# A change to a kernel

A Trainium2 kernel in raw Bass. Each change is traced through the code before it is run; then its result is given, and at the end why.

## The inputs

From the reference program:

~~~python
D_MODEL = 1024
BATCH = 1
SEQ = 256
DEPTH = 2
N_EVEN = (DEPTH + 1) // 2
N_ODD = DEPTH // 2
CHUNK = 64
CONV_K = 4
LN_EPS = 1e-5
NORM_EPS = 1e-6
RET_H = 4
RET_DK = D_MODEL // 8
RET_DV = D_MODEL // 4
ROPE_BASE = 10000.0
ML_H = 4
ML_DK = D_MODEL // 8
ML_DV = D_MODEL // 4
GLA_H = 4
GLA_DK = D_MODEL // 8
GLA_DV = D_MODEL // 4
GLA_RANK = 16
GLA_TAU = 16.0
SSD_HEADDIM = 64
SSD_DINNER = D_MODEL
SSD_H = SSD_DINNER // SSD_HEADDIM
SSD_GROUPS = 4
SSD_HPG = SSD_H // SSD_GROUPS
SSD_N = 128
N_EXPERTS = 16
N_EXPERT_GROUPS = 4
EXPERTS_PER_GROUP = N_EXPERTS // N_EXPERT_GROUPS
TOP_K = 2
GROUP_SCORE_TOPK = 2
D_FF = D_MODEL // 2
DEEPNORM_ALPHA = (2.0 * DEPTH) ** 0.25
DEEPNORM_BETA = (8.0 * DEPTH) ** -0.25
RET_SPLITS = (RET_H * RET_DK, RET_H * RET_DK, RET_H * RET_DV, RET_H * RET_DV)
ML_SPLITS = (ML_H * ML_DK, ML_H * ML_DK, ML_H * ML_DV, ML_H * ML_DV, ML_H, ML_H)
P_AB = sum(RET_SPLITS) + sum(ML_SPLITS)
MIX_AB = RET_H * RET_DV + ML_H * ML_DV
~~~

The reference program's inputs, by name, type and shape:

~~~text
x: float32 [1, 256, 1024]
positions: int32 [1, 256]
w_in_ab: float32 [1, 1024, 6152]
ret_norm_g: float32 [1, 1024]
ml_conv_w: float32 [1, 4, 1024]
ml_conv_b: float32 [1, 1024]
ml_b_i: float32 [1, 4]
ml_b_f: float32 [1, 4]
ml_norm_g: float32 [1, 1024]
w_out_ab: float32 [1, 2048, 1024]
w_in_cd: float32 [1, 1024, 6176]
gla_w_alpha: float32 [1, 16, 512]
gla_b_alpha: float32 [1, 512]
gla_norm_g: float32 [1, 1024]
ssd_conv_w: float32 [1, 4, 2048]
ssd_conv_b: float32 [1, 2048]
ssd_dt_bias: float32 [1, 16]
ssd_a_log: float32 [1, 16]
ssd_d: float32 [1, 16]
ssd_norm_g: float32 [1, 1024]
w_out_cd: float32 [1, 2048, 1024]
w_router: float32 [1024, 16]
b_router: float32 [16]
moe_w_gate: float32 [2, 16, 1024, 512]
moe_w_up: float32 [2, 16, 1024, 512]
moe_w_down: float32 [2, 16, 512, 1024]
ln_mix_g: float32 [2, 1024]
ln_mix_b: float32 [2, 1024]
ln_ffn_g: float32 [2, 1024]
ln_ffn_b: float32 [2, 1024]
~~~

## The kernel

This version passes the check below. Parts that the changes do not touch are left out, as marked.

~~~python
from contextlib import ExitStack
import numpy as np
import concourse.bass as bass
from concourse import mybir
F32 = mybir.dt.float32
I32 = mybir.dt.int32
ALU = mybir.AluOpType
ACT = mybir.ActivationFunctionType
AX = mybir.AxisListType
P = 128
SEQ = 256
TB = SEQ // P
D = 1024
KC = D // P
UNIT = 512
HEADS = 4
DK = 128
DV = 256
FF = 512
EXPERTS = 16
GROUPS = 4
PER_GROUP = EXPERTS // GROUPS
SSD_HEADS = 16
SSD_HD = 64
GLA_RANK = 16
MIX = 2048
CAUSAL = SEQ + P
# ... lines 28 to 49 left out
C_ID, C_CAP, C_MASK, C_DIST = 0, 128, 128 + CAUSAL, 128 + 2 * CAUSAL
# ... lines 51 to 54 left out
C_ALL = C_RES + P
# ... lines 56 to 64 left out
    half = np.arange(P) % (DK // 2)
# ... lines 66 to 86 left out
ROWS_CD = dict(norm=0, conv_w=16, conv_b=80, b_alpha=96, n=100)
def build(nc, a, out):
    with ExitStack() as ctx:
        def sb(name, shape, dt=F32):
            return ctx.enter_context(nc.sbuf_tensor(name, shape, dt))
        def sem(name):
            return ctx.enter_context(nc.semaphore(name))
        ctx.enter_context(nc.allow_non_contiguous_dma(reason="a few small parameter loads"))
        bank = [ctx.enter_context(nc.psum_tensor(f"bank{i}", [P, 512], F32)) for i in range(8)]
        ring = sb("ring", [P, RING, KC * UNIT])
        consts = sb("consts", [P, C_ALL])
        h = sb("h", [P, TB, D])
        hT = sb("hT", [P, KC, SEQ])
        feat = sb("feat", [P, 24, SEQ])
        tok = sb("tok", [P, 4, TB, D])
        yT = sb("yT", [P, MIX // P, SEQ])
# ... lines 103 to 105 left out
        cols_cd = sb("cols_cd", [P, ROWS_CD["n"]])
# ... lines 107 to 109 left out
        w_router = sb("w_router", [P, KC, EXPERTS])
        b_router = sb("b_router", [P, EXPERTS])
        ln_cols = sb("ln_cols", [P, 2, 2, KC])
        w_logit = sb("w_logit", [P, KC, SLOTS])
        logit_fix = sb("logit_fix", [P, 2, 2, EXPERTS])
        edge = sb("edge", [P, 2, HEADS])
        hits = sb("hits", [P, TB, 25])
# ... lines 117 to 123 stand in the diff
        gate_col = sb("gate_col", [P, 2, TB, 16])
        stat = sb("stat", [P, 8, 6])
        mv = sb("mv", [P, TB, 2])
        rstd = sb("rstd", [P, TB])
        rec = sb("rec", [P, TB])
        eps = sb("eps", [P, 2])
        route = sb("route", [P, 8, TB, EXPERTS])
# ... lines 131 to 136 left out
        cap = consts[:, C_CAP:C_CAP + CAUSAL]
# ... lines 138 to 141 left out
        all_ones = cmask[:, P:2 * P]
        trig = yT[:, 0:4, :].rearrange("p a t -> p (a t)").rearrange("p (a n) -> p a n", n=512)
        pos_i = yT[:, 4, :].bitcast(I32)
        pos_f = yT[:, 5, :]
        angle = yT[:, 6, :]
        turns = yT[:, 7:9, :]
        rot = yT[:, 10:14, :].rearrange("p a t -> p (a t)").rearrange("p (a n) -> p a n", n=512)
        bcum = yT[:, 8:12, :]
# ... lines 150 to 158 stand in the diff
        sil = flat(feat[:, 8:10, :])
        hid = flat(feat[:, 10:12, :])
        hid_t = flat(feat[:, 12:14, :]).rearrange("p (k n) -> p k n", n=P)
        ye = feat[:, 14:22, :].rearrange("p (t a) n -> p t (a n)", t=TB)
        selw = feat[:, 22, :].rearrange("p (t n) -> p t n", t=TB)
        selw_t = feat[:, 23, :].rearrange("p (t n) -> p t n", t=TB)
        sel = tok[:, 1, 0, :].rearrange("p (t e n) -> p t e n", t=TB, n=SLOTS)
# ... lines 166 to 180 left out
        ready = [sem(f"bank{i}_ready") for i in range(8)]
        stored = [sem(f"bank{i}_stored") for i in range(8)]
# ... lines 183 to 195 left out
        h_ready = sem("h_ready")
# ... lines 197 to 199 left out
        dec_arg = sem("dec_arg")
        dec_done = sem("dec_done")
        dec_used = sem("dec_used")
        prob_ready = sem("prob_ready")
# ... lines 204 to 208 left out
        gate_ok = sem("gate_ok")
        var_ready = sem("var_ready")
        rstd_ready = sem("rstd_ready")
        y_done = sem("y_done")
        kscale = sem("kscale")
        kexp = sem("kexp")
        kused = sem("kused")
# ... lines 216 to 221 stand in the diff
        rank_in = sem("rank_in")
        load_ready = sem("load_ready")
        class More:
            def __init__(self, layer):
# ... lines 226 to 231 left out
                self.slots = sem(f"more{layer}_slots")
                self.done = sem(f"more{layer}_done")
# ... lines 234 to 238 left out
            def claim(self, eng, i, b, k):
                if k:
                    eng.wait_ge(self.stored[b], i * MORE_USES[b] + k)
        uses = [0] * 8
        plan = {}
        def job(name, *banks):
            plan[name] = {b: uses[b] for b in banks}
            for b in banks:
                uses[b] += 1
        flip = [0]
        mores = [More(layer) for layer in range(2)]
        def pair_job(name):
            job(name, *((0, 1), (2, 3))[flip[0] % 2])
            flip[0] += 1
# ... lines 253 to 294 left out
        for hd in range(2):
            job(f"s_ret{hd}", 4 + hd % 2)
        pair_job("ab6")
        for hd in range(2):
            job(f"y_ret{hd}", 6 + hd % 2)
        for hd in range(2, 4):
            job(f"s_ret{hd}", 4 + hd % 2)
        pair_job("ab7")
        for hd in range(2, 4):
# ... lines 304 to 308 left out
        for hd in range(2):
            job(f"s_ml{hd}", 4 + hd % 2)
        pair_job("ab10")
        for hd in range(2):
            job(f"y_ml{hd}", 6 + hd % 2)
        for hd in range(2, 4):
            job(f"s_ml{hd}", 4 + hd % 2)
        pair_job("ab11")
        for hd in range(2, 4):
# ... lines 318 to 330 left out
        for n in range(2, 6):
            pair_job(f"cd{n}")
        for hd in range(2):
            job(f"s_gla{hd}", 4 + hd % 2)
        pair_job("cd6")
# ... lines 336 to 359 stand in the diff
        def wait_ready(eng, name, b):
            eng.wait_ge(ready[b], plan[name][b] + 1)
        def wait_stored(eng, name, b):
            eng.wait_ge(stored[b], plan[name][b] + 1)
        def unit_no(layer, n):
# ... lines 365 to 371 stand in the diff
                name = ("ab", "cd")[layer] + str(u)
                b = max(plan[name])
                return ready[b], plan[name][b] + 1
            if u < LAYER_UNITS - 1:
# ... lines 376 to 389 left out
        par_list = [
# ... lines 391 to 405 left out
            (tail_cd[:, :, GLA_RANK:],
             a["w_in_cd"][0, :, CD_TAIL_DT:CD_TAIL_DT + SSD_HEADS].rearrange("(k p) n -> p k n", p=P)),
            (w_alpha[:, :], a["gla_w_alpha"][0]),
            (w_router[:, :, :], a["w_router"].rearrange("(p k) n -> p k n", p=P)),
            (b_router[:, :], a["b_router"].rearrange("(o n) -> o n", o=1).to_broadcast([P, EXPERTS])),
            (ln_cols[:, :, 0, :], a["ln_mix_g"].rearrange("l (p k) -> p l k", p=P)),
            (ln_cols[:, :, 1, :], a["ln_mix_b"].rearrange("l (p k) -> p l k", p=P)),
            (ml_bias[:, 0:1], a["ml_b_i"].rearrange("o n -> n o")),
# ... lines 414 to 420 stand in the diff
        @block.sync
        def _(sp):
            def load(par, count):
                for dst, src in par:
                    sp.dma_start(dst, src).then_inc(count, 16)
            load(par_list[0:1], par_in)
            for b in range(TB):
                sp.dma_start(h[:, b, :], a["x"][0, b * P:(b + 1) * P, :]).then_inc(x_in, 16)
            load(par_list[1:PAR_FIRST], par_in)
            def stream(n, dst, src):
                if n >= RING:
                    sp.wait_ge(*freed(n - RING))
                half = dst.shape[1] // 2
                sp.dma_start(dst[:, 0:half, :], src[:, 0:half, :]).then_inc(ring_full[n % RING], 16)
                sp.dma_start(dst[:, half:, :], src[:, half:, :]).then_inc(ring_rest[n % RING], 16)
            def slot(n, k):
                return ring[:, n % RING, :].rearrange("p (k n) -> p k n", k=k)
            for layer, (units, w_out) in enumerate(((AB_UNITS, "w_out_ab"), (CD_UNITS, "w_out_cd"))):
# ... lines 439 to 453 left out
                def stream_two(n, k, src, half):
                    rows = slice(half * k // 2, (half + 1) * k // 2)
                    for e in range(2):
                        sp.wait_ge(*freed(n + e - RING, half))
                        sp.dma_start(slot(n + e, k)[:, rows, :], src[e][:, rows, :]) \
                            .then_inc((ring_full, ring_rest)[half][(n + e) % RING], 16)
                def stream_pair(i):
                    for j, (src, _, k) in list(enumerate(pair))[0::2]:
                        if i == PAIRS - 1 and j == 4:
                            for c in range(k):
                                for e in range(2):
                                    n = n0 + 6 * i + j + e
                                    sp.wait_ge(*freed(n - RING))
                                    sp.dma_start(slot(n, k)[:, c, :], src[layer, 2 * i + e, :, c, :]) \
                                        .then_inc(last_in[c], 16)
                        elif i != EARLY_PAIR or j >= EARLY:
                            for half in range(2):
                                stream_two(n0 + 6 * i + j, k, src[layer, 2 * i:2 * i + 2], half)
                def fetch_early(j, half):
                    unit = src_of_early[j]
# ... lines 474 to 494 stand in the diff
                fetch_early(0, 1)
                for i in range(1, PAIRS - 1):
                    stream_pair(i)
                sp.wait_ge(load_ready, layer + 1)
                load = sp.value_load(load_i[0:1, 0:1], min_val=0, max_val=P)
                with sp.If(load > SLOTS):
                    at = n0 + 6 * (PAIRS - 2)
                    for j in range(6):
                        sp.wait_ge(ring_full[(at + j) % RING], landed(at + j))
                        sp.wait_ge(ring_rest[(at + j) % RING], landed(at + j))
                    more = mores[layer]
                    with sp.Fori(0, PASSES - 1) as p:
                        with sp.Fori(0, QUADS) as i:
                            for half in range(2):
                                sp.wait_ge(more.slots, p * PAIRS + i * 2 + (half + 1))
# ... lines 510 to 513 left out
                    sp.wait_ge(more.slots, (PASSES - 1) * PAIRS + 1)
# ... lines 515 to 518 left out
            for b in range(TB):
                for q in range(2):
                    cols = slice(q * 512, (q + 1) * 512)
                    sp.wait_ge(row_ready, 2 * b + q + 1)
                    sp.dma_start(out[0, b * P:(b + 1) * P, cols], h[:, b, cols]).then_inc(out_done, 16)
            sp.wait_ge(out_done, 32 * TB)
        @block.gpsimd
        def _(pool):
            lns = [("ln_mix_g", "ln_mix_b", 0), ("ln_ffn_g", "ln_ffn_b", 0),
                   ("ln_mix_g", "ln_mix_b", 1), ("ln_ffn_g", "ln_ffn_b", 1)]
# ... lines 529 to 536 stand in the diff
        def _(pe):
            def claim(name, b):
                if plan[name][b]:
                    pe.wait_ge(stored[b], plan[name][b])
            def mm(o, l, r, start=True, stop=True):
                return nc.tensor.matmul(o, l, r, start=start, stop=stop)
# ... lines 543 to 555 left out
                for j in range(2):
                    for b in plan[f"{tag}{j}"]:
                        wait_stored(pe, f"{tag}{j}", b)
            def unit_in(n):
# ... lines 560 to 569 stand in the diff
                            if m == 0 and k == KC // 2:
                                rest_in(n)
                            last = mm(bank[b][:, (m % 2) * SEQ:(m % 2 + 1) * SEQ], columns(w, k, m), hT[:, k, :],
                                      k == 0, k == KC - 1)
                    last.then_inc(ready[b], 1)
            def token_unit(name, n, ts=range(TB), ks=range(KC)):
                unit_in(n)
                w = ring[:, n % RING, :].rearrange("p (k n) -> p k n", k=KC)
                for t in ts:
                    b = list(plan[name])[t]
                    for k in ks:
                        if k == 0:
                            claim(name, b)
                        if t == 0 and k == KC // 2:
                            rest_in(n)
                        last = mm(bank[b][:, :], hT[:, k, t * P:(t + 1) * P], w[:, k, :], k == 0, k == KC - 1)
                        if k == KC - 1:
                            last.then_inc(ready[b], 1)
            plain = lambda w, k, m: w[:, k, m * P:(m + 1) * P]
            pairs = lambda w, k, m: w[:, k, (m // 2) * SEQ + m % 2:(m // 2 + 1) * SEQ:2]
            def weights_out(layer, u, t, ks=range(4), halves=range(2), done=False):
# ... lines 591 to 607 left out
            def y_turn(layer, n):
                name = f"yturn{layer}_{n}"
                if layer and n < 2:
                    wait_stored(pe, "y_gla3", first_of("y_gla3"))
                else:
                    pe.wait_ge(y_done, 8 * layer + (4, 4, 2 + 4 * (1 - layer), 4 + 4 * (1 - layer))[n])
                src = tok[:, 1 if n < 2 else 3, :, :]
                for q, b in enumerate(plan[name]):
                    claim(name, b)
                    for k in range(2):
                        c = (4 * n + 2 * q + k) % 8
                        for t in range(TB):
                            last = nc.tensor.transpose(bank[b][:, k * SEQ + t * P:k * SEQ + (t + 1) * P],
                                                       src[:, t, c * P:(c + 1) * P], ident)
                    last.then_inc(ready[b], 1)
            def values(name, b, n_prob, v, start_cols=0, width=DV, n_heads=1, den=None, tell=True, slots=None):
                for t in range(TB):
                    for j in range(t + 1):
                        lhs = slots[:, t * P:(t + 1) * P] if j == 0 else slots[:, SEQ:SEQ + P]
                        last = mm(bank[b][:, t * DV + start_cols:t * DV + start_cols + width], lhs, v(j),
                                  j == 0, j == t)
                return last
# ... lines 630 to 703 left out
            def y_ret(hd):
# ... lines 705 to 711 left out
                values("", b, 0, lambda j: tok[:, 0, j, hd * DV:(hd + 1) * DV],
                       slots=prob[:, hd % 2, :]).then_inc(ready[b], 1)
# ... lines 714 to 721 left out
            def y_ml(hd):
# ... lines 723 to 729 left out
                slots = prob[:, hd % 2, :]
# ... lines 731 to 761 left out
            def turned(layer, parts):
                for n in parts:
                    for b in plan[f"yturn{layer}_{n}"]:
                        wait_stored(pe, f"yturn{layer}_{n}", b)
# ... lines 766 to 854 left out
            def experts(layer):
# ... lines 856 to 913 left out
                for i in range(QUADS):
# ... lines 915 to 923 left out
                    for pair in range(2):
                        at = 2 * i + pair
                        rows = lambda k, e: slots_of(xg[i % 2][:, k, :], pair, e)
# ... lines 927 to 965 left out
            def more_experts(layer, it, i):
# ... lines 967 to 984 left out
                for pair in range(2):
                    rows = lambda k, e: slots_of(xg[0][:, k, :], pair, e)
# ... lines 987 to 1003 left out
                    nc.tensor.matmul(bank[4][:, 0:1], zero_row, consts[0:1, 0:1], start=False, stop=False,
                                     skip_group_check=True).then_inc(w.slots, 1)
# ... lines 1006 to 1011 left out
            def overflow(layer, pending):
# ... lines 1013 to 1016 left out
                with pe.If(load > SLOTS):
                    pending()
                    nc.tensor.matmul(bank[4][:, 0:1], zero_row, consts[0:1, 0:1], start=False, stop=False,
                                     skip_group_check=True).then_inc(more.slots, 1)
# ... lines 1021 to 1059 left out
            pe.wait_ge(gate_ok, 2)
# ... lines 1061 to 1077 left out
            def y_gla(hd):
                b = first_of(f"y_gla{hd}")
                claim(f"y_gla{hd}", b)
                wait_stored(pe, f"s_gla{hd}", first_of(f"s_gla{hd}"))
                if hd == 0:
                    for u in (2, 3):
                        for bb in plan[f"cd{u}"]:
                            wait_stored(pe, f"cd{u}", bb)
                values("", b, 0, lambda j: tok[:, 0, j, hd * DV:(hd + 1) * DV],
                       slots=prob[:, hd % 2, :]).then_inc(ready[b], 1)
# ... lines 1088 to 1092 left out
            token_unit("cd4", unit_no(1, 4), (0,))
            y_gla(1)
            token_unit("cd4", unit_no(1, 4), (1,))
            s_gla(2)
            token_unit("cd5", unit_no(1, 5), (0,))
            s_gla(3)
# ... lines 1099 to 1112 stand in the diff
                for q, b in enumerate(plan[f"xs_turn{n}"]):
                    claim(f"xs_turn{n}", b)
                    t, c0 = n // 2, 4 * (n % 2) + 2 * q
                    for c in range(2):
# ... lines 1117 to 1165 stand in the diff
            turn_z(1, 0)
            weights_out(1, 3, 1, ks=(0, 1), halves=(0,))
            router(1, 0)
            weights_out(1, 3, 1, ks=(2, 3), halves=(0,))
            logits(1, 0)
            weights_out(1, 2, 1, halves=(1,), done=True)
# ... lines 1172 to 1177 left out
        def _(act):
            steps = [0]
            roots = [0]
            def step(ins):
                ins.then_inc(act_step, 1)
                steps[0] += 1
            def settle():
                act.wait_ge(act_step, steps[0])
            def fn(o, i, f, **kw):
                return nc.scalar.activation(o, i, f, **kw)
# ... lines 1188 to 1194 left out
            def token_unit(name, f, ts=range(TB)):
                i, half = tok_sets[name]
                for t in ts:
                    b = list(plan[name])[t]
                    wait_ready(act, name, b)
                    fn(tok[:, i, t, half * 512:(half + 1) * 512], bank[b][:, :], f).then_inc(stored[b], 1)
            def root(e, src, t=None):
                roots[0] += 1
                if not t:
                    act.preload_act_table_set("natural_log_exp_and_others")
                act.wait_ge(var_ready, roots[0])
                r = slice(0, TB) if t is None else slice(t, t + 1)
                step(fn(rstd[:, r], src[:, r], ACT.Ln, bias=eps[:, e:e + 1]))
                settle()
                fn(rstd[:, r], rstd[:, r], ACT.Exp, scale=-0.5).then_inc(rstd_ready, 1)
            def y_turns(layer, cols, parts):
                for n in parts:
                    b = list(plan[f"yturn{layer}_{n}"])[1]
                    wait_ready(act, f"yturn{layer}_{n}", b)
                    for k in range(2):
                        c = 4 * n + 2 + k
                        ins = fn(yT[:, c, :], bank[b][:, k * SEQ:(k + 1) * SEQ], ACT.Copy, scale=cols[:, c:c + 1])
                        step(ins) if k == 0 else ins.then_inc(stored[b], 1)
            def conv_unit(name, first, cols, w0, b0, tile0, n_done):
                for m in range(4):
                    b = list(plan[name])[m // 2]
                    wait_ready(act, name, b)
                    fn(feat[:, first + m, :], bank[b][:, (m % 2) * SEQ:(m % 2 + 1) * SEQ], ACT.Identity,
                       scale=cols[:, w0 + tile0 + m:w0 + tile0 + m + 1],
                       bias=cols[:, b0 + tile0 + m:b0 + tile0 + m + 1]).then_inc(conv_first, 1)
# ... lines 1225 to 1232 left out
            fn(trig[:, 0, 0:SEQ], turns[:, 0, :], ACT.Sin).then_inc(trig_done, 1)
            fn(trig[:, 0, SEQ:512], turns[:, 1, :], ACT.Sin).then_inc(trig_done, 1)
# ... lines 1235 to 1291 left out
            def moe(layer):
# ... lines 1293 to 1334 left out
                for i in range(QUADS):
# ... lines 1336 to 1341 left out
                    for pair in range(2):
                        wait_ready(act, f"gate{layer}_{i}{pair}", 2)
                        fn(sil, bank[2][:, :], ACT.Silu).then_inc(stored[2], 1)
                        wait_ready(act, f"hid{layer}_{i}{pair}", 0)
                        fn(flat(hid_t), bank[0][:, :], ACT.Copy).then_inc(stored[0], 1)
# ... lines 1347 to 1354 left out
            for t in range(TB):
                b = list(plan[f"ffn_turn{t}"])[1]
                wait_ready(act, f"ffn_turn{t}", b)
                for k in range(4):
                    g, c = ROWS_AB["ln_g"] + 4 + k, ROWS_AB["ln_b"] + 4 + k
                    ins = fn(hT[:, 4 + k, t * P:(t + 1) * P], bank[b][:, k * P:(k + 1) * P], ACT.Identity,
                             scale=cols_ab[:, g:g + 1], bias=cols_ab[:, c:c + 1])
# ... lines 1362 to 1368 left out
            fn(ssd_par[:, 1:2], ssd_par[:, 1:2], ACT.Exp).then_inc(gate_b, 1)
# ... lines 1370 to 1372 left out
            fn(flat(gtmp), flat(gtmp), ACT.Ln, bias=1.0).then_inc(gate_b, 1)
            def gla_head(hd):
                act.wait_ge(dec_arg, hd + 1)
                fn(dec[:, hd, 0:SEQ], dec[:, hd, 0:SEQ], ACT.Exp, scale=1.0 / GLA_TAU).then_inc(dec_done, 1)
                fn(dec[:, hd, SEQ:], bcum[:, hd, P:], ACT.Exp, scale=1.0 / GLA_TAU,
                   bias=edge[:, 1, hd:hd + 1]).then_inc(kexp, 1)
                fn(k_far[:, hd % 2, :], bcum[:, hd, 0:P], ACT.Exp, scale=-1.0 / GLA_TAU,
                   bias=edge[:, 0, hd:hd + 1]).then_inc(kexp, 1)
                if hd:
                    wait_ready(act, f"s_gla{hd - 1}", first_of(f"s_gla{hd - 1}"))
                for i in range(SEQ // GLA_BLOCK):
                    s, k = i // 4 * P, 8 * hd + i
                    fn(k_blocks[:, i, :], bcum[:, hd, s:s + P], ACT.Exp, scale=-1.0 / GLA_TAU,
                       bias=gate_col[:, 0, :, :].rearrange("p a b -> p (a b)")[:, k:k + 1]).then_inc(kexp, 1)
# ... lines 1387 to 1393 left out
            token_unit("cd4", ACT.Silu)
            root(1, mv[:, :, 1])
            root(1, mv[:, :, 1])
            gla_head(3)
            token_unit("cd5", ACT.Silu)
            root(1, mv[:, :, 1])
# ... lines 1400 to 1421 stand in the diff
            V = nc.vector
            steps = [0]
            roots = [0]
            lns = [0]
            def step(ins):
                ins.then_inc(dve_step, 1)
                steps[0] += 1
            def settle():
                dve.wait_ge(dve_step, steps[0])
            def link(ins):
                step(ins)
                settle()
# ... lines 1434 to 1474 left out
            def rotate(name, first):
                for q, b in enumerate(plan[name]):
# ... lines 1477 to 1486 left out
                    V.tensor_tensor(feat[:, first + 2 * q:first + 2 * q + 2, :], two(rot[:, 0, :]),
                                    two(rot[:, 1, :]), ALU.add).then_inc(rot_ready, 1)
# ... lines 1489 to 1513 left out
            def logit_weights(layer):
                wide = lambda x: x.rearrange("p (k o) -> p k o", o=1).to_broadcast([P, KC, EXPERTS])
# ... lines 1516 to 1527 left out
            def decay_args(name, heads, buf, n0):
                for q, b in enumerate(plan[name]):
                    wait_ready(dve, name, b)
                    for r in (2 * q, 2 * q + 1):
                        for j in range(2):
                            ins = V.scalar_tensor_tensor(
                                out=buf(r)[:, j * SEQ:j * SEQ + SEQ - j * P],
                                in0=bank[b][:, (r % 2) * SEQ + j * P:(r % 2 + 1) * SEQ],
                                scalar=heads(r, j), in1=cap[:, j * SEQ:j * SEQ + SEQ - j * P],
                                op0=ALU.add, op1=ALU.min)
                            if j == 0:
                                step(ins)
                            else:
                                ins.then_inc(stored[b] if r % 2 else dec_arg, 1)
# ... lines 1542 to 1561 left out
            def wait_root():
                roots[0] += 1
                dve.wait_ge(rstd_ready, roots[0])
                dve.wait_ge(var_ready, roots[0])
            def decayed(s_name, b, n_prob, scale, factor, n_dec):
                wait_ready(dve, s_name, b)
                dve.wait_ge(dec_done, n_dec) if n_dec else None
                return V.scalar_tensor_tensor(out=prob[:, n_prob % 2, :], in0=bank[b][:, 0:CAUSAL], scalar=scale,
                                              in1=factor, op0=ALU.mult, op1=ALU.mult)
# ... lines 1571 to 1596 left out
            def taps(name, first, cols, w0, n_tiles, tile0, n_done):
                for m in range(4):
                    b = list(plan[name])[m // 2]
                    dve.wait_ge(conv_first, n_done + m + 1)
                    for back in (1, 2, 3):
                        o = feat[:, first + m, back:SEQ]
                        c = w0 + (3 - back) * n_tiles + tile0 + m
                        ins = V.scalar_tensor_tensor(
                            out=o, in0=bank[b][:, (m % 2) * SEQ:(m % 2 + 1) * SEQ - back],
                            scalar=cols[:, c:c + 1], in1=o, op0=ALU.mult, op1=ALU.add)
                        link(ins) if back < 3 else ins.then_inc(conv_sum, 1)
# ... lines 1608 to 1613 left out
            def y_turns(layer, cols, parts):
                for n in parts:
                    b = list(plan[f"yturn{layer}_{n}"])[0]
                    wait_ready(dve, f"yturn{layer}_{n}", b)
                    for k in range(2):
                        c = 4 * n + k
                        ins = V.tensor_scalar(yT[:, c, :], bank[b][:, k * SEQ:(k + 1) * SEQ], cols[:, c:c + 1], None,
                                              ALU.mult)
                        step(ins) if k == 0 else ins.then_inc(stored[b], 1)
# ... lines 1623 to 1913 left out
            def gla_head(hd):
                blocks = lambda x: x.rearrange("p (i c) -> p i c", c=GLA_BLOCK)
                V.tensor_tensor(blocks(dec[:, hd, 0:SEQ]), blocks(bcum[:, hd, :]),
                                bcum[:, hd, GLA_MID::GLA_BLOCK].rearrange("p (i o) -> p i o", o=1)
                                .to_broadcast([P, SEQ // GLA_BLOCK, GLA_BLOCK]), ALU.subtract).then_inc(dec_arg, 1)
# ... lines 1919 to 1922 left out
                dve.wait_ge(dec_done, 8 + hd + 1)
# ... lines 1924 to 1931 left out
            def p_gla(hd):
                b = first_of(f"s_gla{hd}")
                if hd > 1:
                    wait_ready(dve, f"y_gla{hd - 2}", first_of(f"y_gla{hd - 2}"))
                decayed(f"s_gla{hd}", b, hd, QK_SCALE, cmask, 0).then_inc(stored[b], 1)
            def square_mean(src):
                for t in range(TB):
                    link(V.bn_stats(stat[:, t, :], src(t)))
                    link(V.bn_aggr(mv[:, t, :], stat[:, t, :]))
                link(V.tensor_tensor(mv[:, :, 0], mv[:, :, 0], mv[:, :, 0], ALU.mult))
                V.tensor_tensor(mv[:, :, 1], mv[:, :, 1], mv[:, :, 0], ALU.add).then_inc(var_ready, 1)
            def y_gla(hd):
# ... lines 1944 to 1948 left out
                for bb in plan["cd4" if hd < 2 else "cd5"]:
                    wait_stored(dve, "cd4" if hd < 2 else "cd5", bb)
                for t in range(TB):
# ... lines 1952 to 1954 left out
                    ins.then_inc(stored[b], 1) if t else step(ins)
            cw = ROWS_CD["conv_w"]
# ... lines 1957 to 1964 left out
            gla_head(3)
            p_gla(3)
            y_gla(2)
# ... lines 1968 to 1975 stand in the diff
                    wait_ready(dve, f"xs_turn{n}", b)
                    t, c0 = n // 2, 4 * (n % 2) + 2 * q
                    heads = lambda x: x.rearrange("p (n d) -> p n d", d=SSD_HD)
# ... lines 1979 to 2021 stand in the diff
                wait_root()
                for q in range(2):
                    b, cols = 4 + 2 * t + q, slice(q * 512, (q + 1) * 512)
                    V.scalar_tensor_tensor(out=h[:, t, cols], in0=bank[b][:, :], scalar=mv[:, t, 0:1],
                                           in1=lnp[:, 0, cols], op0=ALU.subtract, op1=ALU.mult).then_inc(stored[b], 1)
                for q in range(2):
                    cols = slice(q * 512, (q + 1) * 512)
                    wait_stored(dve, "ffn1", 4 + 2 * t + q)
                    V.scalar_tensor_tensor(out=h[:, t, cols], in0=h[:, t, cols], scalar=rstd[:, t:t + 1],
                                           in1=lnp[:, 1, cols], op0=ALU.mult, op1=ALU.add).then_inc(row_ready, 1)
# ... lines 2032 to 2052 left out
~~~

## The check

Each version is built for the chip and then run in the instruction-level simulator with its race detector on. The run must end, and the outputs must be finite and agree with the reference within bounds. A version can fail by a data race, a semaphore race, a deadlock, NaN or inf, wrong values, a read of memory that it has not written, or a refusal by the build. The simulator fills memory that was never written with NaN and refuses most reads of bytes that still belong to an earlier tile.

## Change 1, to the kernel above

~~~diff
--- before.py
+++ after.py
@@ -117,7 +117,7 @@
         low = sb("low", [P, TB])
         ml_bias = sb("ml_bias", [HEADS, 2])
         ssd_par = sb("ssd_par", [SSD_HEADS, 2])
-        ssd_d = sb("ssd_d", [P, SSD_HEADS])
+        ssd_d = sb("ssd_d", [P, KC])
         prob = sb("prob", [P, 2, CAUSAL])
         gate_row = sb("gate_row", [16, 5, SEQ])
         ones_col = sb("ones_col", [P, 1])
@@ -150,9 +150,15 @@
         gtmp = yT[:, 12:16, :]
         k_blocks = gtmp.rearrange("p a t -> p (a t)").rearrange("p (i s) -> p i s", s=P)
         k_far = yT[:, 6, :].rearrange("p (h s) -> p h s", s=P)
-        xdt = yT[:, 8:16, :].rearrange("p a t -> p (a t)").rearrange("p (b n) -> p b n", b=TB)
+        xdt = tok[:, 0, :, :]
         dec = yT[:, 0:6, :].rearrange("p a t -> p (a t)").rearrange("p (r n) -> p r n", n=CAUSAL)
-        ssd_dec = feat[:, 0:6, :].rearrange("p a t -> p (a t)").rearrange("p (r n) -> p r n", n=CAUSAL)
+        by_head = lambda x: x.rearrange("p a t -> p (a t)").rearrange("p (r n) -> p r n", n=CAUSAL)
+        ssd_dec = (by_head(feat[:, 0:6, :]), tok[:, 1, :, :].rearrange("p a t -> p (a t)")[:, 0:4 * CAUSAL]
+                   .rearrange("p (r n) -> p r n", n=CAUSAL))
+        inv_rms = feat[:, 6:8, :]
+        cum_rows = tok[:, 2, :, :].rearrange("p a t -> p (a t)").rearrange("p (r n) -> p r n", n=SEQ)
+        z_rows = tok[:, 3, :, :].rearrange("p a t -> p (a t)").rearrange("p (r n) -> p r n", n=SEQ)
+        cum_out = nc.dram_tensor("cum_out", (SSD_HEADS, SEQ), F32, kind="Internal").ap()
         mlexp = feat[:, 16:22, :].rearrange("p a t -> p (a t)").rearrange("p (r n) -> p r n", n=CAUSAL)
         flat = lambda x: x.rearrange("p a t -> p (a t)")
         xg = (feat[:, 0:8, :], hT)
@@ -216,6 +222,13 @@
         r_exp = sem("r_exp")
         r_arg = sem("r_arg")
         fix_in = sem("fix_in")
+        cum_stored = sem("cum_stored")
+        cum_in = sem("cum_in")
+        cum_used = sem("cum_used")
+        sq_arg = sem("sq_arg")
+        sq_ready = sem("sq_ready")
+        rms_ready = sem("rms_ready")
+        y_cols = sem("y_cols")
         fix_ready = sem("fix_ready")
         sel_ready = sem("sel_ready")
         selw_ready = sem("selw_ready")
@@ -336,24 +349,23 @@
         for hd in range(2):
             job(f"y_gla{hd}", 6 + hd % 2)
         pair_job("cd7")
+        pair_job("yturn1_0")
+        pair_job("yturn1_1")
         for hd in range(2, 4):
             job(f"s_gla{hd}", 4 + hd % 2)
         pair_job("cd8")
         for hd in range(2, 4):
             job(f"y_gla{hd}", 6 + hd % 2)
+        for n in range(4):
+            job(f"xs_turn{n}", 4 + 2 * (n % 2), 5 + 2 * (n % 2))
         for n in range(9, 12):
             pair_job(f"cd{n}")
-        pair_job("yturn1_0")
-        pair_job("yturn1_1")
-        for n in range(4):
-            pair_job(f"xs_turn{n}")
         job("mix1", 0, 1, 2, 3)
         for g in range(GROUPS):
-            job(f"cum{g}", 4, 5)
-            job(f"s_ssd{g}", 6)
-            job(f"y_ssd{g}", 7)
-        job("yturn1_2", 4, 5)
-        job("yturn1_3", 6, 7)
+            job(f"s_ssd{g}", 4 + g % 2)
+            job(f"y_ssd{g}", 6 + g % 2)
+        for g in range(GROUPS):
+            job(f"sq_ssd{g}", 4 + g % 2)
         moe_jobs(1)
         def first_of(name):
             return min(plan[name])
@@ -365,7 +377,7 @@
             return layer * (LAYER_UNITS + MOE_UNITS) + n
         tok_sets = {"ab2": (0, 0), "ab3": (0, 1), "ab4": (1, 0), "ab5": (1, 1), "ab8": (2, 0), "ab9": (2, 1),
                     "ab10": (3, 0), "ab11": (3, 1), "cd2": (0, 0), "cd3": (0, 1), "cd4": (1, 0), "cd5": (1, 1),
-                    "cd10": (3, 0), "cd11": (3, 1)}
+                    }
         def freed(n, half=1):
             layer, u = divmod(n, LAYER_UNITS + MOE_UNITS)
             if u < 12:
@@ -414,7 +426,8 @@
             (ml_bias[:, 1:2], a["ml_b_f"].rearrange("o n -> n o")),
             (ssd_par[:, 0:1], a["ssd_dt_bias"].rearrange("o n -> n o")),
             (ssd_par[:, 1:2], a["ssd_a_log"].rearrange("o n -> n o")),
-            (ssd_d[:, :], a["ssd_d"].to_broadcast([P, SSD_HEADS])),
+            (ssd_d[0:SSD_HD, :], a["ssd_d"][:, 0::2].to_broadcast([SSD_HD, KC])),
+            (ssd_d[SSD_HD:, :], a["ssd_d"][:, 1::2].to_broadcast([SSD_HD, KC])),
         ]
         PAR_FIRST = 13
         block = ctx.enter_context(nc.Block())
@@ -474,21 +487,20 @@
                     sp.dma_start(early[j][half], unit[:, half * (KC // 2):(half + 1) * (KC // 2), :]) \
                         .then_inc(early_in, 16)
                 src_of_early = [gate[layer, 2 * EARLY_PAIR + e] for e in range(EARLY)]
-                y_last, turn_last = ("y_ret3", "y_gla3")[layer], f"yturn{layer}_3"
+                y_last = ("y_ret3", "y_ssd3")[layer]
                 for half in range(2):
                     stream_two(n0, KC, gate[layer, 0:2], half)
                 sp.wait_ge(ready[first_of(y_last)], plan[y_last][first_of(y_last)] + 1)
                 fetch_early(1, 0)
                 if layer == 0:
-                    sp.wait_ge(ready[max(plan[turn_last])], plan[turn_last][max(plan[turn_last])] + 1)
-                    fetch_early(1, 1)
+                    sp.wait_ge(ready[max(plan["yturn0_3"])], plan["yturn0_3"][max(plan["yturn0_3"])] + 1)
+                else:
+                    sp.wait_ge(sq_arg, KC)
+                fetch_early(1, 1)
                 for half in range(2):
                     stream_two(n0 + 2, KC, up[layer, 0:2], half)
                 sp.wait_ge(out_used, layer * (OUT_UNITS - 1) + 2)
                 fetch_early(0, 0)
-                if layer == 1:
-                    sp.wait_ge(ready[max(plan[turn_last])], plan[turn_last][max(plan[turn_last])] + 1)
-                    fetch_early(1, 1)
                 for half in range(2):
                     stream_two(n0 + 4, FF // P, down[layer, 0:2], half)
                 sp.wait_ge(ready[3], plan[f"mix{layer}"][3] + 1)
@@ -529,8 +541,20 @@
             for n, (g, b, l) in enumerate(lns):
                 if n % 2:
                     pool.wait_ge(h_ready, TB * n)
+                elif n == 0:
+                    pool.wait_ge(y_done, 8)
                 else:
-                    pool.wait_ge(y_done, (8, 0, 12)[n])
+                    pool.wait_ge(gate_ok, 2)
+                    pool.dma_start(cum_out, gate_row[0:SSD_HEADS, 3, :]).then_inc(cum_stored, 16)
+                    pool.wait_ge(cum_stored, 16)
+                    pool.wait_ge(h_ready, 2 * TB)
+                    for half in range(2):
+                        if half:
+                            pool.wait_ge(cum_used, 1)
+                        rows = cum_out[half * KC:(half + 1) * KC, :].rearrange("(o h) t -> o (h t)", o=1)
+                        pool.dma_start(cum_rows.rearrange("p r n -> p (r n)"), rows.to_broadcast([P, KC * SEQ])) \
+                            .then_inc(cum_in, 16)
+                    pool.wait_ge(cum_used, 2)
                 pool.dma_start(lnp[:, 0, :], a[g][l:l + 1, :].to_broadcast([P, D])).then_inc(ln_in, 16)
                 pool.dma_start(lnp[:, 1, :], a[b][l:l + 1, :].to_broadcast([P, D])).then_inc(ln_in, 16)
         @block.tensor
@@ -560,10 +584,11 @@
                 pe.wait_ge(ring_full[n % RING], landed(n))
             def rest_in(n):
                 pe.wait_ge(ring_rest[n % RING], landed(n))
-            def feature_unit(name, n, columns):
+            def feature_unit(name, n, columns, qs=range(2)):
                 unit_in(n)
                 w = ring[:, n % RING, :].rearrange("p (k n) -> p k n", k=KC)
-                for q, b in enumerate(plan[name]):
+                for q in qs:
+                    b = list(plan[name])[q]
                     claim(name, b)
                     for m in (2 * q, 2 * q + 1):
                         for k in range(KC):
@@ -1099,14 +1124,12 @@
             y_gla(2)
             token_unit("cd5", unit_no(1, 5), (1,))
             y_gla(3)
-            for u in range(6, 9):
-                feature_unit(f"cd{u}", unit_no(1, u), plain)
-            feature_unit("cd9", unit_no(1, 9), plain)
-            for u in (10, 11):
-                token_unit(f"cd{u}", unit_no(1, u))
+            feature_unit("cd6", unit_no(1, 6), plain)
+            feature_unit("cd7", unit_no(1, 7), plain)
             y_turn(1, 0)
             y_turn(1, 1)
-            for u in range(6, 10):
+            feature_unit("cd8", unit_no(1, 8), plain)
+            for u in (6, 7):
                 for bb in plan[f"cd{u}"]:
                     wait_stored(pe, f"cd{u}", bb)
             for n in range(4):
@@ -1117,49 +1140,67 @@
                         last = nc.tensor.transpose(bank[b][:, c * P:(c + 1) * P],
                                                    feat[:, 8 + c0 + c, t * P:(t + 1) * P], ident)
                     last.then_inc(ready[b], 1)
-            for g in range(GROUPS):
-                for q, b in enumerate(plan[f"cum{g}"]):
-                    claim(f"cum{g}", b)
-                    for r in (2 * q, 2 * q + 1):
-                        hd = 4 * g + r
-                        last = mm(bank[b][:, (r % 2) * SEQ:(r % 2 + 1) * SEQ],
-                                  consts[0:16, C_ID + hd:C_ID + hd + 1].to_broadcast([16, P]),
-                                  gate_row[0:16, 3, :])
-                    last.then_inc(ready[b], 1)
+            feature_unit("cd9", unit_no(1, 9), plain)
+            def s_ssd(g):
                 b = first_of(f"s_ssd{g}")
                 claim(f"s_ssd{g}", b)
+                if g == 0:
+                    for u in (8, 9):
+                        for bb in plan[f"cd{u}"]:
+                            wait_stored(pe, f"cd{u}", bb)
                 score_group(b, feat[:, 16 + g, :], feat[:, 20 + g, :], full).then_inc(ready[b], 1)
-                if g == 1:
-                    turned(1, (0, 1))
-                if g == 1:
-                    weights_out(1, 0, 0)
-                elif g == 2:
-                    weights_out(1, 1, 0)
-                elif g == 3:
-                    weights_out(1, 0, 1, done=True)
+            def y_ssd(g):
                 b = first_of(f"y_ssd{g}")
                 claim(f"y_ssd{g}", b)
                 if g == 0:
                     for n in range(4):
                         for bb in plan[f"xs_turn{n}"]:
                             wait_stored(pe, f"xs_turn{n}", bb)
-                for r in range(4):
-                    hd = 4 * g + r
-                    if r < 3:
-                        pe.wait_ge(prob_ready, HEADS + 3 * g + r + 1)
+                for c in range(2):
+                    if c == 0:
+                        pe.wait_ge(prob_ready, HEADS + g + 1)
                     else:
                         wait_stored(pe, f"s_ssd{g}", first_of(f"s_ssd{g}"))
-                    last = values("", b, 0, lambda j: xdt[:, j, hd * SSD_HD:(hd + 1) * SSD_HD],
-                                  start_cols=r * SSD_HD, width=SSD_HD, slots=prob[:, hd % 2, :])
-                    if r < 3:
-                        last.then_inc(kused, 1)
+                    for j in range(2):
+                        for e in range(2):
+                            hd = 4 * g + 2 * c + e
+                            probs = ssd_dec[g % 2][:, 2 * c + e, j * SEQ:j * SEQ + SEQ - j * P]
+                            last = nc.tensor.matmul(
+                                bank[b][e * SSD_HD:(e + 1) * SSD_HD, c * SEQ + j * P:(c + 1) * SEQ],
+                                xdt[:, j, hd * SSD_HD:(hd + 1) * SSD_HD], probs, start=j == 0, stop=j == 1,
+                                skip_group_check=True)
                 last.then_inc(ready[b], 1)
-            y_turn(1, 2)
+            def sq_ssd(g):
+                b = first_of(f"sq_ssd{g}")
+                claim(f"sq_ssd{g}", b)
+                pe.wait_ge(sq_ready, 2 * g + 2)
+                for c in range(2):
+                    last = mm(bank[b][:, 0:SEQ], all_ones, yT[:, KC + 2 * g + c, :], c == 0, c == 1)
+                last.then_inc(ready[b], 1)
+            feature_unit("cd10", unit_no(1, 10), plain, (0,))
+            s_ssd(0)
+            s_ssd(1)
+            feature_unit("cd10", unit_no(1, 10), plain, (1,))
+            y_ssd(0)
+            feature_unit("cd11", unit_no(1, 11), plain, (0,))
+            y_ssd(1)
+            s_ssd(2)
+            s_ssd(3)
+            feature_unit("cd11", unit_no(1, 11), plain, (1,))
+            turned(1, (0, 1))
+            weights_out(1, 0, 0)
+            y_ssd(2)
+            weights_out(1, 1, 0)
+            y_ssd(3)
+            sq_ssd(0)
+            sq_ssd(1)
+            weights_out(1, 0, 1, done=True)
+            sq_ssd(2)
+            sq_ssd(3)
             weights_out(1, 1, 1, done=True)
-            y_turn(1, 3)
-            turned(1, (2,))
+            pe.wait_ge(y_cols, 4)
             weights_out(1, 2, 0)
-            turned(1, (3,))
+            pe.wait_ge(y_cols, 8)
             for half in range(2):
                 weights_out(1, 3, 0, halves=(half,))
             weights_out(1, 2, 1, halves=(0,))
@@ -1400,22 +1441,45 @@
             root(1, mv[:, :, 1])
             conv_unit("cd6", 8, cols_cd, ROWS_CD["conv_w"] + 48, ROWS_CD["conv_b"], 0, 8)
             conv_unit("cd7", 12, cols_cd, ROWS_CD["conv_w"] + 48, ROWS_CD["conv_b"], 4, 12)
+            y_turns(1, cols_cd, (0, 1))
+            def ssd_exps(g):
+                for r in range(4):
+                    act.wait_ge(dec_arg, HEADS + 4 * g + r + 1)
+                    fn(ssd_dec[g % 2][:, r, :], ssd_dec[g % 2][:, r, :], ACT.Exp).then_inc(dec_done, 1)
+            def z_unit(name, first):
+                for q, b in enumerate(plan[name]):
+                    wait_ready(act, name, b)
+                    fn(z_rows[:, first + 2 * q:first + 2 * q + 2, :].rearrange("p r n -> p (r n)"), bank[b][:, :],
+                       ACT.Silu).then_inc(stored[b], 1)
+            def squares(g):
+                for c in range(2):
+                    act.wait_ge(sq_arg, 2 * g + c + 1)
+                    fn(yT[:, KC + 2 * g + c, :], feat[:, KC + 2 * g + c, :], ACT.Square).then_inc(sq_ready, 1)
+            def norm_rows(g):
+                b = first_of(f"sq_ssd{g}")
+                if g > 1:
+                    act.wait_ge(y_cols, 2 * (g - 1))
+                wait_ready(act, f"sq_ssd{g}", b)
+                fn(inv_rms[:, g % 2, :], bank[b][:, 0:SEQ], ACT.Ln, scale=1.0 / (2 * P), bias=eps[:, 1:2]) \
+                    .then_inc(stored[b], 1)
+                wait_stored(act, f"sq_ssd{g}", b)
+                fn(inv_rms[:, g % 2, :], inv_rms[:, g % 2, :], ACT.Exp, scale=-0.5).then_inc(rms_ready, 1)
             conv_unit("cd8", 16, cols_cd, ROWS_CD["conv_w"] + 48, ROWS_CD["conv_b"], 8, 16)
+            ssd_exps(0)
             conv_unit("cd9", 20, cols_cd, ROWS_CD["conv_w"] + 48, ROWS_CD["conv_b"], 12, 20)
-            for u in (10, 11):
-                token_unit(f"cd{u}", ACT.Silu)
-            y_turns(1, cols_cd, (0, 1))
-            act.preload_act_table_set("natural_log_exp_and_others")
-            for g in range(GROUPS):
-                for r in range(4):
-                    if r % 2:
-                        b = list(plan[f"cum{g}"])[r // 2]
-                        wait_stored(act, f"cum{g}", b)
-                    else:
-                        act.wait_ge(dec_arg, HEADS + 2 * g + r // 2 + 1)
-                    fn(ssd_dec[:, r, :], ssd_dec[:, r, :], ACT.Exp).then_inc(dec_done, 1)
-                root(1, mv[:, :, 1])
-            y_turns(1, cols_cd, (2, 3))
+            ssd_exps(1)
+            z_unit("cd10", 0)
+            z_unit("cd11", 4)
+            squares(0)
+            squares(1)
+            ssd_exps(2)
+            ssd_exps(3)
+            norm_rows(0)
+            norm_rows(1)
+            squares(2)
+            squares(3)
+            norm_rows(2)
+            norm_rows(3)
             moe(1)
         @block.vector
         def _(dve):
@@ -1968,8 +2032,6 @@
             y_gla(3)
             taps("cd6", 8, cols_cd, cw, 16, 0, 8)
             taps("cd7", 12, cols_cd, cw, 16, 4, 12)
-            taps("cd8", 16, cols_cd, cw, 16, 8, 16)
-            taps("cd9", 20, cols_cd, cw, 16, 12, 20)
             y_turns(1, cols_cd, (0, 1))
             for n in range(4):
                 for q, b in enumerate(plan[f"xs_turn{n}"]):
@@ -1979,43 +2041,68 @@
                     nh = 2 * P // SSD_HD
                     h0 = c0 * P // SSD_HD
                     wide = lambda x: x.rearrange("p (n o) -> p n o", o=1).to_broadcast([P, nh, SSD_HD])
-                    link(V.tensor_tensor(heads(tok[:, 2, t, c0 * P:(c0 + 2) * P]), heads(bank[b][:, 0:2 * P]),
-                                         wide(ssd_d[:, h0:h0 + nh]), ALU.mult))
                     V.tensor_tensor(heads(xdt[:, t, c0 * P:(c0 + 2) * P]), heads(bank[b][:, 0:2 * P]),
                                     wide(gate_col[:, 1, t, h0:h0 + nh]), ALU.mult).then_inc(stored[b], 1)
+            def ssd_args(g):
+                dve.wait_ge(cum_in, 16 * (g // 2 + 1))
+                for r in range(4):
+                    for j in range(2):
+                        ins = V.scalar_tensor_tensor(
+                            out=ssd_dec[g % 2][:, r, j * SEQ:j * SEQ + SEQ - j * P],
+                            in0=cum_rows[:, 4 * (g % 2) + r, j * P:SEQ], scalar=route[:, 5, j, 4 * g + r:4 * g + r + 1],
+                            in1=cap[:, j * SEQ:j * SEQ + SEQ - j * P], op0=ALU.add, op1=ALU.min)
+                        if j:
+                            ins.then_inc(dec_arg, 1)
+                if g % 2:
+                    dve.wait_ge(dec_arg, HEADS + 4 * g + 4)
+                    V.tensor_copy(low[:, 0:1], ones_col[:, :]).then_inc(cum_used, 1)
+            def ssd_probs(g):
+                b = first_of(f"s_ssd{g}")
+                wait_ready(dve, f"s_ssd{g}", b)
+                for r in range(4):
+                    dve.wait_ge(dec_done, 12 + 4 * g + r + 1)
+                    probs = ssd_dec[g % 2][:, r, :]
+                    ins = V.tensor_tensor(probs, bank[b][:, 0:CAUSAL], probs, ALU.mult)
+                    if r % 2:
+                        ins.then_inc(prob_ready if r == 1 else stored[b], 1)
+            def ssd_gate(g):
+                b = first_of(f"y_ssd{g}")
+                wait_ready(dve, f"y_ssd{g}", b)
+                for c in range(2):
+                    x = feat[:, KC + 2 * g + c, :]
+                    ins = V.scalar_tensor_tensor(out=x, in0=x, scalar=ssd_d[:, 2 * g + c:2 * g + c + 1],
+                                                 in1=bank[b][:, c * SEQ:(c + 1) * SEQ], op0=ALU.mult, op1=ALU.add)
+                    step(ins) if c == 0 else ins.then_inc(stored[b], 1)
+                wait_stored(dve, f"y_ssd{g}", b)
+                settle()
+                bz = list(plan[f"cd{10 + g // 2}"])[g % 2]
+                wait_stored(dve, f"cd{10 + g // 2}", bz)
+                for c in range(2):
+                    x = feat[:, KC + 2 * g + c, :]
+                    V.tensor_tensor(x, x, z_rows[:, 2 * g + c, :], ALU.mult).then_inc(sq_arg, 1)
+            def ssd_norm(g):
+                dve.wait_ge(rms_ready, g + 1)
+                dve.wait_ge(sq_arg, 2 * g + 2)
+                for c in range(2):
+                    k = KC + 2 * g + c
+                    V.scalar_tensor_tensor(out=yT[:, k, :], in0=feat[:, k, :], scalar=cols_cd[:, k:k + 1],
+                                           in1=inv_rms[:, g % 2, :], op0=ALU.mult, op1=ALU.mult).then_inc(y_cols, 1)
+            ssd_args(0)
+            taps("cd8", 16, cols_cd, cw, 16, 8, 16)
+            ssd_args(1)
+            taps("cd9", 20, cols_cd, cw, 16, 12, 20)
+            ssd_probs(0)
+            ssd_probs(1)
+            ssd_gate(0)
+            ssd_args(2)
+            ssd_gate(1)
+            ssd_args(3)
+            ssd_probs(2)
+            ssd_probs(3)
+            ssd_gate(2)
+            ssd_gate(3)
             for g in range(GROUPS):
-                decay_args(f"cum{g}", lambda r, j: route[:, 5, j, 4 * g + r:4 * g + r + 1],
-                           lambda r: ssd_dec[:, r, :], 0)
-                sbk, yb = first_of(f"s_ssd{g}"), first_of(f"y_ssd{g}")
-                for r in range(4):
-                    hd = 4 * g + r
-                    if r >= 2:
-                        dve.wait_ge(kused, 3 * g + r - 1)
-                    elif g:
-                        dve.wait_ge(kused, 3 * g)
-                        wait_ready(dve, f"y_ssd{g - 1}", first_of(f"y_ssd{g - 1}"))
-                    ins = decayed(f"s_ssd{g}", sbk, hd, 1.0, ssd_dec[:, r, :], 12 + hd + 1)
-                    ins.then_inc(prob_ready if r < 3 else stored[sbk], 1)
-                wait_ready(dve, f"y_ssd{g}", yb)
-                cols = slice(g * DV, (g + 1) * DV)
-                if g == 0:
-                    for u in (10, 11):
-                        for bb in plan[f"cd{u}"]:
-                            wait_stored(dve, f"cd{u}", bb)
-                for t in range(TB):
-                    ins = V.tensor_tensor(tok[:, 2, t, cols], bank[yb][:, t * DV:(t + 1) * DV],
-                                          tok[:, 2, t, cols], ALU.add)
-                    ins.then_inc(stored[yb], 1) if t else step(ins)
-                wait_stored(dve, f"y_ssd{g}", yb)
-                for t in range(TB):
-                    link(V.tensor_tensor(tok[:, 3, t, cols], tok[:, 3, t, cols], tok[:, 2, t, cols], ALU.mult))
-                square_mean(lambda t: tok[:, 3, t, cols])
-                wait_root()
-                for t in range(TB):
-                    ins = V.tensor_scalar(tok[:, 3, t, cols], tok[:, 3, t, cols], rstd[:, t:t + 1], None, ALU.mult)
-                    link(ins) if t == 0 else ins.then_inc(y_done, 1)
-                dve.wait_ge(y_done, 8 + g + 1)
-            y_turns(1, cols_cd, (2, 3))
+                ssd_norm(g)
             moe(1)
             dve.wait_ge(ln_in, 128)
             def last_norm(t):
~~~

### Trace

1. Hunks in order.
 - `ssd_d` becomes `[P, KC]`.
 - `xdt` moves from yT 8:16 to `tok[:,0]`. `ssd_dec` becomes two buffers (feat 0:6 and `tok[:,1]`, 1536 of 2048 columns). New views are `inv_rms` (feat 6:8), `cum_rows` (tok 2) and `z_rows` (tok 3), with DRAM `cum_out`.
 - Seven semaphores are added.
 - Jobs are reordered: yturn1_0/1 follow cd7, xs_turn uses banks 4..7, s_ssd/sq_ssd use 4/5, y_ssd uses 6/7. The cum and yturn1_2/3 jobs go.
 - cd10/cd11 leave `tok_sets`. One parameter DMA becomes two.
 - Early-fetch waits change on sync. Pool stores and broadcasts the cum rows.
 - `feature_unit` gains `qs`. The PE, ACT and DVE SSD sections are rewritten feature-major.

2. Job order against PE issue order. Pair banks: plan gives cd6, cd7, yturn0, yturn1, cd8, cd9, cd10, cd11, mix1; PE issues the same sequence. Bank 4: s_gla2, xs0, xs2, s0, s2, sq0, sq2. Bank 6: y_gla2, xs1, xs3, y0, y2. PE issues each bank in that order. Four xs_turn flips vanish, an even number.

3. `freed` for cd10/cd11 waits on `ready[max bank]`. With `qs=(0,)` then `(1,)`, the second call signals the larger bank last, after all weights are read. Is the second half of the slot awaited? `rest_in(n)` runs at m == 0 in the first call, and PE is in order. Closed.

4. Parameters. `a["ssd_d"][:, 0::2]` is [1,8], broadcast to [64,8]; row half e, column k then holds D of head 2k+e. The number of `par_late` increments grows by 16; the wait on the total is left out and cannot be judged.

5. Pool. For n == 2: `gate_ok` 2 (the wait PE also used before reading `gate_row[..,3,:]`), store, `cum_stored` 16, `h_ready` 4, then broadcast. The Trainium skill's DMA page requires waiting for the first DMA's full completion before a dependent DMA; `pool.wait_ge(cum_stored, 16)` does that. Second half waits `cum_used` 1, so `cum_in` goes 16 then 32 without mixing.

6. Who held tok 2 before? The layer-0 readers are done by `h_ready` 4, the end of the layer-0 FFN norm. If `lnp` (definition left out) shares tok 2, its load for n == 2 follows `cum_used` 2, raised after `dec_arg` reaches 4+12+4 = 20. The old `y_done` 12 wait has no producer now, and it is removed; y_turn(1,2) and (1,3), which waited 10 and 12, are gone too.

7. `ssd_args`. Row 4*(g%2)+r in half g//2 is head 4g+r: g=0 row 0, g=1 r=3 row 7, g=3 r=3 row 7 of half 1, head 15. Arguments keep the old scalar and cap slices. Does ACT see the j=0 part when only j=1 increments? DVE is a strict FIFO and the increment sits on the later instruction's completion, as the old `step(ins)` on j=0 was never awaited before ACT's Exp either. That latter fact is no proof, but the pipeline flush after each DVE op places j=0's end before j=1's. Closed.

8. Counts. `dec_arg` base 4 (gla waits hd+1), then 4g+r+1: ACT waits 5 to 20. `dec_done` base 12, DVE waits 13 to 28. `prob_ready` base 4, one per group: 5 to 8; heads 2,3 use `stored[s_ssd]`. All match increments.

9. Reuse of ssd_dec. Buffer 0 is first written after DVE has met y_gla3 and xs_turn ready, so GLA reads of feat 0:6 are over. Buffer 1 (tok 1) is read by y_turn(1,0/1); PE issues these before xs_turn, and DVE waited for xs_turn3. `ssd_args(2)` follows `ssd_gate(0)`, which waited ready y_ssd0; `ssd_args(3)` follows gate(1). Closed.

10. `xdt` in tok 0: the GLA values there are last read by PE y_gla3, and DVE's y_gla(3) precedes the xs_turn writes. Early fetch (1,0) now waits y_ssd3, the last reader.

11. `y_ssd` matmul: stationary [128 src, 64], moving [128 src, 256 or 128], output partitions 0:64 or 64:128, columns c*256+j*128 to (c+1)*256. Widths agree. Does e=1's start destroy e=0's partial sum? Order is j0e0, j0e1, j1e0, j1e1. The Trainium skill's PSUM page says a first matmul clears only the quadrants it writes: e=1 clears 64..127 only. c=1's start clears c=0 bits after c=0 is finished. Column tiles may share a bank on disjoint partitions. The accumulation holds.

12. `ssd_gate`: head 4g+2c+e lands on tile 2g+c, rows e*64; `x` is feat 8+2g+c. D column 2g+c matches step 4. z tile 2g+c comes from unit 10+g//2, q=g%2, exactly `bz`. In-place chain: `wait_stored` and `settle()` precede the multiply. PE's transposes of x are done.

13. Squares go to yT 8..15. Old contents (bcum, gtmp) are consumed by GLA, ordered through PE and DVE. `sq_ssd` sums two tiles with `all_ones`; scale 1/256 gives the group mean; Ln then Exp(-0.5). `norm_rows` waits its own `stored` before the in-place Exp; bank 4's earlier increments were claimed already, so only ACT's can satisfy it. `inv_rms` reuse: g=2 waits `y_cols` 2, g=3 waits 4. `ssd_norm` overwrites yT after `rms_ready`, which follows PE's read.

14. Cycle search. DVE: args0, taps8, args1, taps9, probs0,1, gate0, args2, gate1, args3, probs2,3, gate2,3, norms. ACT: conv8, exps0, conv9, exps1, z10, z11, squares0,1, exps2,3, norm0,1, squares2,3, norm2,3. z11's second bank needs PE past y_ssd(1), s_ssd(2), s_ssd(3); these need only probs0,1, which need exps0,1. Squares0,1 need gate0,1, whose z banks are already stored. Norm0 needs PE sq_ssd(0), after y_ssd(3), needing probs3, needing exps3: earlier on ACT. Norm2 needs ssd_norm(0), after gate3, needing nothing later on ACT. No cycle.

15. Sync: `sq_arg` KC=8 comes from gate3, with out units streamed before n0. PE needs no MoE unit for it. z in tok 3 is last read there, so fetch_early(1,1) is safe. `out_used` still gets two done calls, (1,0,1) and (1,1,1), before early (0,0).

16. Output weights: y_cols 4 covers yT 8..11 for unit 2, and 8 covers unit 3; `turned(1,(0,1))` covers units 0 and 1. Roots: four `root` and four `wait_root`/`square_mean` pairs go together, so counts stay equal.

17. `low[:, 0:1]` dummy copies: the second follows `cum_in` 32, itself after `cum_used` 1; later router writes follow the norm load after `cum_used` 2. Ordered.

18. Weighing: the riskiest new access is the y_ssd accumulation with two column tiles in one bank, closed by the quadrant rule in step 11; next is the tok 2 reuse, closed by `pool.wait_ge(cum_used, 2)`. No printed line yields a failure; residual risk lies in unseen parameter waits and buffer aliases. The forecast is a pass.

Verdict before the run: it passes the check (chance of passing: 80 in 100).

### Result

The version passed the check. It also gave the right result on a Trainium2 chip.

## Why change 1 passed

A near version deadlocked:

~~~text
DeadlockException: Deadlock detected!
simulate(): machine quiescent with 37 timeline(s) still parked — deadlock:
  core 0 I-2936: parked on SemWait { wait: SyncWait { sync_type: semaphore, id: 108, ant_name: Some("bank0_stored"), wait_mode: sem_ge_imm, wait_value: Some(31), wait_reg: None }, receive_overhead_ns: 29 }
  core 0 I-464: parked on SemWait { wait: SyncWait { sync_type: semaphore, id: 103, ant_name: Some("bank3_ready"), wait_mode: sem_ge_imm, wait_value: Some(36), wait_reg: None }, receive_overhead_ns: 0 }
[cut]
~~~

From that version to this one:

~~~diff
--- before.py
+++ after.py
@@ -357,8 +357,6 @@
         for hd in range(2, 4):
             job(f"y_gla{hd}", 6 + hd % 2)
-        for n in range(2):
-            job(f"xs_turn{n}", 4 + 2 * n, 5 + 2 * n)
-        for n in (2, 3):
-            pair_job(f"xs_turn{n}")
+        for n in range(4):
+            job(f"xs_turn{n}", 4 + 2 * (n % 2), 5 + 2 * (n % 2))
         for n in range(9, 12):
             pair_job(f"cd{n}")
~~~

The easiest place to break was the bank plan for `xs_turn`. DVE runs its whole `for n in range(4)` loop of `xs_turn` reads before `ssd_args(0)` and `taps("cd8", ...)`, and `taps` still reads cd8's banks, so their release (its line is left out) has to come after it. PE issues cd8 first, then the four turns. The line `job(f"xs_turn{n}", 4 + 2 * (n % 2), 5 + 2 * (n % 2))` makes turns 2 and 3 claim only what turns 0 and 1 used, which DVE stores earlier in that same loop.

The near version gave turns 2 and 3 to `pair_job`. The pairs then run cd8, turn 2, turn 3, cd9, so turn 3 falls on cd8's pair. PE's `claim("xs_turn3", b)` needs cd8 stored, while DVE needs turn 3 ready before reaching `taps("cd8", ...)`. The PE wait is likely the one parked on `bank0_stored` at 31. The wait on `bank3_ready` at 36 is likely sync's `freed` wait for cd9, on the other pair. The cut message does not name either engine.

The old kernel also used `pair_job` for the turns, but both `taps("cd8", ...)` and `taps("cd9", ...)` stood before the loop. The deciding rule comes from the code: a bank's claim must not need a store that has to come after a wait for that claim's result, on whichever engine that wait stands.

The trace in hindsight. The forecast was right. Step 2 listed the orders that matter (bank 4: xs0 then xs2; bank 6: xs1 then xs3) but did not say why they protect. Step 14 began DVE's list at "args0", leaving out the turn loop where the near version locked, and step 18 named a different risk.

Step 7 has its row mapping right but closes on a false reason: "the pipeline flush after each DVE op places j=0's end before j=1's". The Trainium skill's VectorE page calls it a start-to-start gap, not a data-visibility fence.

Steps 4, 6, 10 and 15 lean on left-out lines: the `par_late` total, the `lnp` and `early` buffers, the output-unit stream. The pass settles these doubts for the simulator, and the chip gave the right result.

To carry over. When a change moves a bank's release, or a read that it has to come after, later in one engine's program, replay the bank plan in job order and check that no claim for a result this engine awaits earlier falls on that unreleased bank.
